# A change to a kernel

A Trainium2 kernel in raw Bass. Each change is traced through the code before it is run; then its result is given, and at the end why.

## The inputs

From the reference program:

~~~python
D_MODEL = 1024
BATCH = 1
SEQ = 512
DEPTH = 1
HEAD_DIM = 64
NSA_HEADS = 8
NSA_KV_HEADS = 2
SWA_HEADS = 8
SWA_KV_HEADS = 2
CMP_BLOCK = 32
CMP_STRIDE = 16
CMP_HIDDEN = 256
SLC_BLOCK = 64
N_SELECT = 16
NSA_WINDOW = 512
SWA_WINDOW = 128
Q_BLOCK = 128
RMS_EPS = 1e-6
NEG = -1e30
BIG = 1e30
NSA_WIDTH = NSA_HEADS * HEAD_DIM
SWA_WIDTH = SWA_HEADS * HEAD_DIM
KV_NSA = NSA_KV_HEADS * HEAD_DIM
KV_SWA = SWA_KV_HEADS * HEAD_DIM
SPLIT_SIZES = (NSA_WIDTH, 2 * KV_NSA, 2 * KV_NSA, 2 * KV_NSA, 3 * NSA_HEADS, NSA_WIDTH,
               SWA_WIDTH, 2 * KV_SWA, SWA_WIDTH, 2 * D_MODEL)
D_IN = sum(SPLIT_SIZES)
DEPTH_2 = 2
N_MIXERS = 2
N_A = (DEPTH_2 + 1) // 2
N_B = DEPTH_2 // 2
N_META = 16
EXPAND = 2
E_CONV = EXPAND * D_MODEL
CONV_WIDTH = 3
E_MLSTM = EXPAND * D_MODEL
N_HEADS = 4
DV = E_MLSTM // N_HEADS
DK = DV // 2
QK = N_HEADS * DK
CHUNK = 64
_drawn_inputs = setup_inputs
def setup_inputs(seed=0):
    out = dict(first_inputs(seed))
    for name, value in second_inputs(seed + 1).items():
        if name != "x":
            out[name + "_2"] = value
    return out
def setup_inputs(seed=0):
    import zlib
    import numpy as np
    out = dict(_drawn_inputs(seed))
    spreads = {}
    factors = {'b_ada': 2.928, 'pe_cmp_k': 45.209, 'pe_cmp_v': 8.0, 'mlstm_head_norm_w_2': 4.69}
    for name, (base, spread) in spreads.items():
        noise = np.random.default_rng([zlib.crc32(name.encode()), seed]).standard_normal(out[name].shape)
        drawn = base * np.exp(spread * noise) if base else spread * noise
        out[name] = __import__('jax').numpy.asarray(drawn.astype(out[name].dtype))
    for name, factor in factors.items():
        out[name] = (out[name] * factor).astype(out[name].dtype)
    return out
~~~

## The kernel

This version passes the check below. Parts that the changes do not touch are left out, as marked.

~~~python
import numpy as np
import concourse.bass as bass
from concourse import mybir
from concourse.alu_op_type import AluOpType as ALU
from contextlib import ExitStack
from dataclasses import dataclass
F32 = mybir.dt.float32
F32R = mybir.dt.float32r
ACT = mybir.ActivationFunctionType
AX = mybir.AxisListType
P = 128
D = 1024
KD = D // P
T1 = 512
META = 16
T2 = META + T1
EPS = 1e-6
NEG = -1e30
DH = 64
NH = 8
QT = T1 // P
NPAIR = NH // 2
CB, CS = 32, 16
NC = (T1 - CB) // CS + 1
# ... lines 25 to 27 left out
KE = 2 * D // P
CHUNK = 2048
TB1 = [(0, 0, T1)]
# ... lines 31 to 33 left out
N_PROJ, N_ATT, N_WO, N_OUT = 10, 16, 4, 4
N_CIN, N_COUT, N_MLSTM = 32, 8, 40
STAGES = dict(proj=N_PROJ, att=N_ATT, wo=N_WO, out=N_OUT,
              cin=N_CIN, cout=N_COUT, mlstm=N_MLSTM)
START = {}
for _stage in STAGES:
    START[_stage] = sum(list(STAGES.values())[:len(START)])
# ... lines 41 to 55 left out
class Own:
    def __init__(self, eng, sem):
        self.eng, self.sem, self.n, self.trip, self.per, self.entry = eng, sem, 0, 0, 0, 0
    def up(self, ins):
        ins.then_inc(self.sem, 1)
        self.n += 1
        return ins
    def settle(self):
        self.eng.wait_ge(self.sem, self.trip * self.per + self.n)
# ... lines 65 to 69 left out
def build(nc, wstream, w_ada, w_ada_gate, smalls, x_t, meta_t, out_t):
    ctx = ExitStack()
    with ctx:
        def sb(name, shape, dt=F32, stack=ctx, side="left"):
            return stack.enter_context(nc.sbuf_tensor(name, [P] + list(shape), dt, side=side))
        def psum(name, shape):
            return ctx.enter_context(nc.psum_tensor(name, [P] + list(shape), F32))
        def sem(name):
            return ctx.enter_context(nc.semaphore(name))
# ... lines 79 to 83 left out
        s_hi, s_lo, s_chunk = sem("chunk_hi"), sem("chunk_lo"), sem("chunk_done")
        s_small, s_x, s_const, s_out = sem("small_in"), sem("x_in"), sem("const"), sem("out_stored")
        s_ada = [sem(f"ada{i}") for i in range(N_ADA)]
        s_sum = sem("pool_sums")
        n0, n1, n2, n3, n4, hn = (norm_sems(n) for n in ("n0", "n1", "n2", "n3", "n4", "hn"))
# ... lines 89 to 95 stand in the diff
        s_cmp, s_cmp_out = sem("cmp_tokens"), sem("cmp_tokens_out")
        s_vt, s_vt_out = sem("values_turned"), sem("values_out")
        s_pair, s_scored, s_logits, s_max, s_exp = (sem(n) for n in ("pair_scalars", "scored", "logits", "maxima", "exps"))
        s_pt, s_pt_act, s_pt_dve = sem("prob_turned"), sem("prob_out_act"), sem("prob_out_dve")
# ... lines 100 to 106 stand in the diff
        s_cin_tile, s_cbc_out, s_conv_in = sem("cin_tile"), sem("conv_gates_out"), sem("conv_in_out")
        s_conv_th, s_conv, s_vhi, s_vlo = sem("conv_tanh_done"), sem("conv_done"), sem("conv_hi_done"), sem("conv_lo_done")
        s_conv_mul, s_hn_out = sem("conv_mul"), sem("hn_spread_out")
# ... lines 110 to 118 left out
        lin = [psum("lin0", [2, 512]), psum("lin1", [2, 512])]
        aux = [psum(f"aux{i}", [512]) for i in range(4)]
# ... lines 121 to 123 left out
        xhi = sb("x_hi", [KD, T2], F32R)
        xlo = sb("x_lo", [KD, T2], F32R)
        res = sb("residual", [KD, T2])
# ... lines 127 to 133 stand in the diff
        mask = sb("mask", [P])
        eps = sb("eps", [1])
        small_c = sb("small_inputs", [sum(n for _, n in SMALL)])
# ... lines 137 to 148 left out
        w2k = small_of("w_k2").rearrange("p (k n) -> p k n", k=2)
        w2v = small_of("w_v2").rearrange("p (k n) -> p k n", k=2)
        pe_c = small_of("pe").rearrange("p (s b) -> p s b", s=2)
# ... lines 152 to 158 stand in the diff
        dist_c = sb1("dist_c", [QT, 32])
        mod = sb1("mod", [24])
        scale_c = sb1("scale_c", [KD])
        gate = sb1("gates", [QT, 24])
        gcur = sb1("gates_pair", [2, QT, 3])
        slopes = sb1("slopes", [NH])
        scur = sb1("slopes_pair", [2])
        sinkcur = sb1("sinks_pair", [2])
        seen = sb1("cmp_seen", [1])
# ... lines 168 to 176 stand in the diff
        hid_tok = sb("cmp_hid_tok", [256], stack=stage_c)
        hid = sb("cmp_hid", [2, 2, 2 * NC], stack=stage_c)
        stage_a = ExitStack()
# ... lines 180 to 192 stand in the diff
        stage_d.close()
        stage_e = ExitStack()
        yhi = sb("y_hi", [KD, T1], F32R, stage_e, "right")
        ylo = sb("y_lo", [KD, T1], F32R, stage_e, "right")
        gate_w = sb("ada_gate", [2, CHUNK], stack=stage_e, side="right")
# ... lines 198 to 236 left out
        def _(eng):
            eng.dma_start(res[:, :, META:T2], x_t).then_inc(s_x, 16)
# ... lines 239 to 294 left out
        def group(t, half, col, stride, kts, outs, hi_of, lo_of, ks=None, before=None):
            ks = range(kts) if ks is None else ks
            n = 3 * ks[0]
            for k in ks:
                if before:
                    before(k)
                c0 = k * stride + col
                for w, x in ((whi, hi_of), (whi, lo_of), (wlo, hi_of)):
                    for o, (_, t0, cnt) in outs:
                        ins = t.matmul(o, w[half][:, c0:c0 + P], x(k, t0, cnt), start=(n == 0), stop=(n == 3 * kts - 1))
                    n += 1
            return ins
        def lin_outs(slot, tbs):
            return [(lin[slot][:, b, 0:n], (b, t0, n)) for b, t0, n in tbs]
        def x_hi(k, t0, n):
            return xhi[:, k, t0:t0 + n]
        def x_lo(k, t0, n):
            return xlo[:, k, t0:t0 + n]
# ... lines 313 to 316 left out
        def norm_add_dve(v, nm, k, n, tiles, at=0):
            v.wait_ge(nm.squared, at * tiles + (k + 1))
            if k == 1:
                v.tensor_tensor(ssum[:, 0:n], sq[:, 0, 0:n], sq[:, 1, 0:n], ALU.add).then_inc(nm.added, 1)
            elif k > 1:
                v.wait_ge(nm.added, at * (tiles - 1) + (k - 1))
                v.tensor_tensor(ssum[:, 0:n], ssum[:, 0:n], sq[:, k % 2, 0:n], ALU.add).then_inc(nm.added, 1)
# ... lines 324 to 326 left out
        def total_columns(t, src, tbs, bank_of, first=True, last=True):
# ... lines 328 to 330 left out
        def norm_total_pe(t, nm, tbs, tiles, at=0):
            t.wait_ge(nm.added, at * (tiles - 1) + (tiles - 1))
            total_columns(t, ssum, tbs, lambda j: aux[2]).then_inc(nm.total, 1)
        sum_banks = aux + [lin[0][:, 1, :]]
        def growing_totals_pe(t, nm, tbs, n):
            for k in range(KD):
                t.wait_ge(nm.squared, k + 1)
                total_columns(t, sq[:, k % 2, 0:n], tbs, lambda j: sum_banks[j], k == 0, k == KD - 1).then_inc(nm.added, 1)
        def grown_root_act(a, nm, tbs, width):
            a.wait_ge(nm.added, KD)
            for j, _, ln in token_tiles(tbs):
                ins = a.activation(rcol[0:ln, j:j + 1], sum_banks[j][0:ln, j:j + 1], ACT.Sqrt, bias=eps[0:ln, :],
                                   scale=1.0 / width)
# ... lines 344 to 346 left out
        def norm_root_act(a, nm, tbs, width, at=0):
            a.wait_ge(nm.total, at + 1)
            for rows_, c0, c1 in column_parts(tbs):
                ins = a.activation(rcol[0:rows_, c0:c1], aux[2][0:rows_, c0:c1], ACT.Sqrt, bias=eps[0:rows_, :],
                                   scale=1.0 / width)
            ins.then_inc(nm.root, 1)
        def norm_invert_dve(v, nm, tbs, at=0):
            v.wait_ge(nm.root, at + 1)
# ... lines 355 to 357 left out
        def norm_spread_pe(t, nm, tbs, at=0):
            t.wait_ge(nm.inverse, at + 1)
# ... lines 360 to 365 left out
        def norm_rstd_dve(v, own, nm, tbs):
            v.wait_ge(nm.spread, 1)
            for b, t0, n in tbs:
                own.up(v.tensor_copy(rstd[:, t0:t0 + n], aux[2 + b][:, 0:n]))
            own.settle()
# ... lines 371 to 387 stand in the diff
        PAIR = [(e * DH, e * DH + DH) for e in range(2)]
        @block.tensor
        def _(eng):
            def chunk_ready(first, i=0, per=0):
                eng.wait_ge(s_lo, i * per + (first + 1))
# ... lines 393 to 400 left out
            def project(c, first=False, between=None):
                at = PROJ_ORDER.index(c)
                chunk_ready(START["proj"] + c)
                for g in range(2):
                    if c == 8:
                        eng.wait_ge(s_q, g + 1)
                    elif not first:
                        eng.wait_ge(s_proj_out, 2 * (at - 1) + g + 1)
                    ins = group(eng, c % 2, g * P, 256, KD, lin_outs(g, TB1), x_hi, x_lo,
                                before=(lambda k: eng.wait_ge(s_xlo, k + 1)) if first and g == 0 else None)
                    ins.then_inc(s_chunk if g else s_proj, 1)
                    if g == 0 and between:
                        between()
            def compress(c, src, half):
                chunk_ready(START["proj"] + c)
                eng.wait_ge(s_cin_lo, src + 1)
# ... lines 417 to 421 left out
                ins.then_inc(s_chunk, 1)
            def turn_hidden(src):
                eng.wait_ge(s_hid_tok, src + 1)
                for j in range(2):
                    ins = eng.transpose(aux[2 + src][:, 64 * j:64 * j + 2 * NC], hid_tok[0:2 * NC, P * j:P * j + P],
                                        ident[0:2 * NC, 0:2 * NC])
                ins.then_inc(s_hidT, 1)
# ... lines 429 to 435 stand in the diff
            project(0, first=True)
            project(1)
            compress(2, 0, 0)
# ... lines 439 to 458 left out
            eng.wait_ge(s_cmp_out, 1)
# ... lines 460 to 465 left out
            for g in range(2):
                for j in range(2):
                    ins = eng.matmul(aux[1][0:NC, 128 + g * DH:128 + (g + 1) * DH], hid[:, 1, j, g * NC:(g + 1) * NC],
                                     w2v[:, j, :], start=(j == 0), stop=(j == 1))
            ins.then_inc(s_cmp, 1)
            chunk_ready(START["proj"] + 9)
# ... lines 472 to 505 stand in the diff
                    prob, prob_T = probs[e], probs_T[e]
                    c, g = divmod(s, 2)
                    if g == 0:
# ... lines 509 to 516 stand in the diff
                        eng.transpose(b[0][:, P * j:P * j + P], prob[:, P * j:P * j + P], ident[:])
                    for j in range(i + 1):
                        eng.transpose(b[1][:, P * j:P * j + P], prob[:, 512 + P * j:512 + P * j + P], ident[:])
                    eng.transpose(b[2][0:NC, 0:P], prob[:, 1024:1024 + NC], ident[:])
                    js = (1,) if i == 0 else (0, 1)
                    for j in js:
                        ins = eng.transpose(b[2][:, P + P * j:2 * P + P * j],
# ... lines 524 to 536 stand in the diff
                                       v_of(tile, j, e), start=(j == 0), stop=(j == i))
                    for j in js:
                        ins = eng.matmul(o[:, 3 * DH:4 * DH], prob_T[:, 1152 + P * j:1152 + P * j + P],
                                         v_of(V_B, i - 1 + j, e), start=(j == js[0]), stop=(j == 1))
# ... lines 541 to 559 stand in the diff
            chunk_ready(START["out"])
            for j in range(2):
                eng.wait_ge(s_wo_out, 15 + j)
                w_out_tile(j, range(KD - 1), lambda k: eng.wait_ge(s_ylo, k + 1))
            for j in range(2):
                w_out_tile(j, range(KD - 1, KD), lambda k: eng.wait_ge(s_ylo, k + 1)).then_inc(s_chunk if j else s_out_tile, 1)
            for j in range(2, KD):
# ... lines 567 to 569 left out
                w_out_tile(j).then_inc(s_chunk if j % 2 else s_out_tile, 1)
# ... lines 571 to 580 left out
            with eng.bass.Fori(0, 8, 1, engines=[eng.engine]) as ii:
                for c in range(4):
                    chunk_ready(START["cin"] + c, ii, 4)
                    for g in range(2):
# ... lines 585 to 587 left out
                        else:
                            eng.wait_ge(s_conv_in, ii * 4 + ({0: -1, 1: 0, 4: 1, 5: 2}[j] + CREDIT))
                        ins = group(eng, c % 2, g * P, 256, KD, lin_outs(g, TB2), x_hi, x_lo,
                                    before=(lambda k: eng.wait_ge(s_ulo, k + 1)) if j == 0 else None)
                        ins.then_inc(s_chunk if g else s_cin_tile, 1)
            with eng.bass.Fori(0, 2, 1, engines=[eng.engine]) as ii:
                for c in range(4):
                    chunk_ready(START["cout"] + c, ii, 4)
                    if c < 2:
                        eng.wait_ge(s_conv_in, 31 + c + CREDIT)
                    eng.wait_ge(s_cout, ii * 4 + (c - 1 + CREDIT))
                    group(eng, c % 2, 0, P, KE, lin_outs(c % 2, TB2), lambda k, t0, n: vhi[:, k, t0:t0 + n],
                          lambda k, t0, n: vlo[:, k, t0:t0 + n],
                          before=(lambda k: eng.wait_ge(s_vlo, k + 1) if k >= KE - 2 else None) if c == 0 else None
                          ).then_inc(s_chunk, 1)
# ... lines 603 to 611 left out
            eng.wait_ge(n3.added, KD + CREDIT)
            total_columns(eng, ssum, TB2, lambda j: aux[2]).then_inc(n3.total, 1)
            norm_spread_pe(eng, n3, TB2)
            with eng.bass.Fori(0, LH, 1, engines=[eng.engine]) as ii:
# ... lines 616 to 690 left out
                for j in range(2, KD):
                    if j == 4:
                        chunk_ready(START["mlstm"] + 9, ii, 10)
                    eng.wait_ge(s_mlo_out, ii * 8 + (j - 1 + CREDIT))
                    out_tile(j).then_inc(s_chunk if j % 4 == 3 else s_mlo_tile, 1)
# ... lines 696 to 698 left out
        def _(eng):
# ... lines 700 to 702 left out
            for k in range(KD):
# ... lines 704 to 707 left out
                act(sq[:, k % 2, 0:T1], res[:, k, META:T2], ACT.Square).then_inc(n0.squared, 1)
            eng.wait_ge(s_const, 21)
            grown_root_act(eng, n0, TB1, D)
            eng.dma_start(res[:, :, 0:META], meta_t).then_inc(s_x, 16)
# ... lines 712 to 730 stand in the diff
                if c in (5, 8):
# ... lines 732 to 738 stand in the diff
                    keys, w0 = P * (i + 1), 1056 + (P if i == 0 else 0)
                    eng.wait_ge(s_max, ii * 8 + (s + 1))
                    spans = [(1024, 1024 + NC), (0, keys), (512, 512 + keys), (w0, 1313)]
                    for x, (p0, p1) in enumerate(spans):
                        ins = act(probs[e][:, p0:p1], probs[e][:, p0:p1], ACT.Exp, bias=nmaxs[:, e, x:x + 1],
                                  accum_out=prob_ss[:, e, x:x + 1])
                    ins.then_inc(s_exp, 1)
                for s in range(2 * QT):
# ... lines 747 to 753 left out
                    keys = P * (i + 1)
                    act(probs_T[e][:, 0:keys], att_banks(e)[0][:, 0:keys], ACT.Copy).then_inc(s_pt_act, 1)
                    if s + 1 < 2 * QT:
                        exps(s + 1)
                    if g == 1:
                        eng.wait_ge(s_chunk, ii * 4 + (START["att"] + c + 1))
                    else:
                        eng.wait_ge(s_att, ii * 4 + (c + 1))
                    src = lin[g][:, 0, 0:T1]
                    if c == 0:
# ... lines 764 to 779 stand in the diff
                    k = 2 * c + m
                    eng.wait_ge(s_y, k + 1)
                    act(yhi[:, k, :], tmp[:, 1, 0:T1], ACT.Copy).then_inc(s_yhi, 1)
            eng.dma_start(res[:, :, META:T2], x_t).then_inc(s_x, 16)
            for c in range(N_OUT):
# ... lines 785 to 788 left out
                for g in range(2):
# ... lines 790 to 792 left out
                    else:
                        eng.wait_ge(s_chunk, START["out"] + c + 1)
                    if j >= 2:
                        eng.wait_ge(n1.added, max(j - 2, 1))
                    act(sq[:, g, 0:T1], lin[g][:, 0, 0:T1], ACT.Square, scale=0.5).then_inc(n1.squared, 1)
                    act(m_a[:, j, :], lin[g][:, 0, 0:T1], ACT.Copy, scale=0.5).then_inc(s_out_out, 1)
            norm_root_act(eng, n1, TB1, D)
            for k in range(KD):
                eng.wait_ge(s_x1, k + 1)
                act(xhi[:, k, :], res[:, k, :], ACT.Copy, scale=norm_c[:, 0, k:k + 1]).then_inc(s_uhi, 1)
                if k >= 2:
                    eng.wait_ge(n2.added, k - 1)
                act(sq[:, k % 2, :], res[:, k, :], ACT.Square).then_inc(n2.squared, 1)
            grown_root_act(eng, n2, TB2, D)
            with eng.bass.Fori(0, 8, 1, engines=[eng.engine]) as ii:
                for c in range(4):
                    u = c // 2
                    chunk_lands_and_splits(eng, START["cin"] + c + 1, ii, 4)
                    if c % 2 == 0:
                        for g, dst in ((0, cb), (1, cc)):
                            if g == 1:
                                eng.wait_ge(s_chunk, ii * 4 + (START["cin"] + c + 1))
                            else:
                                eng.wait_ge(s_cin_tile, ii * 4 + (c + 1))
                            eng.wait_ge(s_conv, ii * 2 + (u + CREDIT))
# ... lines 818 to 820 left out
                    else:
                        eng.wait_ge(s_conv_in, ii * 4 + (2 * u + 2 + CREDIT))
                        act(sq[:, 0, :], cz[:], ACT.Tanh, scale=0.5).then_inc(s_conv_th, 1)
                        eng.wait_ge(s_conv, ii * 2 + (u + 1 + CREDIT))
                        act(vhi[:, bass.ds(ii * 2 + u, 1), :].rearrange("p a n -> p (a n)"), tmp[:, u, :],
                            ACT.Copy).then_inc(s_vhi, 1)
            with eng.bass.Fori(0, 2, 1, engines=[eng.engine]) as ii:
                for c in range(4):
                    chunk_lands_and_splits(eng, START["cout"] + c + 1, ii, 4)
                    eng.wait_ge(s_cout, ii * 4 + (c + 1 + CREDIT))
                    r = bass.ds(ii * 4 + c, 1)
                    eng.wait_ge(n3.added, ii * 4 + (c - 1 + CREDIT))
                    act(sq[:, c % 2, :], res[:, r, :].rearrange("p a n -> p (a n)"), ACT.Square).then_inc(n3.squared, 1)
                    act(xhi[:, r, :].rearrange("p a n -> p (a n)"), res[:, r, :].rearrange("p a n -> p (a n)"),
                        ACT.Copy, scale=norm_c[:, 1, r]).then_inc(s_mhi, 1)
# ... lines 836 to 906 left out
        def _(eng):
            own = Own(eng, s_own)
            tt, ts, stt, copy = eng.tensor_tensor, eng.tensor_scalar, eng.scalar_tensor_tensor, eng.tensor_copy
            def move(out, src):
                return ts(out, src, 1.0, None, ALU.mult)
            def flat(ap):
                return ap.rearrange("p a n -> p (a n)")
            eng.sem_inc(s_o, CREDIT)
            eng.sem_inc(s_oT_out, CREDIT)
            eng.sem_inc(s_conv_in, CREDIT)
            eng.sem_inc(s_conv, CREDIT)
            eng.sem_inc(s_cout, CREDIT)
            eng.sem_inc(s_mlo_out, CREDIT)
            eng.wait_ge(s_small, 16)
            for half in range(2):
                ks = slice(half * KD // 2, (half + 1) * KD // 2)
                copy(wg_hi[:, ks, :], wg[:, ks, :]).then_inc(s_wg, 1)
            eng.wait_ge(s_wg, 2)
            tt(wg_lo[:], wg[:], wg_hi[:].bitcast(F32), ALU.subtract).then_inc(s_wg, 1)
# ... lines 926 to 956 left out
            def low(k):
                eng.wait_ge(s_xhi, k + 1)
                stt(xlo[:, k, 0:T1], tmp[:, k % 2, 0:T1], mod[:, k:k + 1], xhi[:, k, 0:T1].bitcast(F32),
                    ALU.add, ALU.subtract).then_inc(s_xlo, 1)
# ... lines 961 to 968 left out
            low(KD - 1)
            def copy_out(c, between=None):
                at = PROJ_ORDER.index(c)
                for g in range(2):
                    if g:
# ... lines 974 to 982 stand in the diff
                    eng.wait_ge(s_cin_lo, src)
# ... lines 984 to 990 stand in the diff
                            ins = tt(cin[r * DH:(r + 1) * DH, 8 * a1:8 * a1 + 8, g, :], rows_of[:, r, :, a1:a1 + NC],
                                     emb[:, r, 8 * a1:8 * a1 + 8].unsqueeze(2).to_broadcast([DH, 8, NC]), ALU.add)
                            if (g, r, a1) != (1, 1, 1):
                                own.up(ins)
                ins.then_inc(s_cin, 1)
                eng.wait_ge(s_cin_hi, src + 1)
# ... lines 997 to 1003 stand in the diff
                    ALU.mult).then_inc(s_hid_tok, 1)
            def hidden_turned(src):
# ... lines 1006 to 1011 stand in the diff
            compression_input(1)
            values_turned(0)
# ... lines 1014 to 1022 stand in the diff
            eng.wait_ge(s_const, 21)
            own.up(ts(gate[:, 0, 0:NH], gate[:, 0, 0:NH], seen[:], None, ALU.mult))
            hidden(1)
            copy_out(8, lambda: hidden_turned(1))
            eng.wait_ge(s_cmp, 2)
            ts(vct[0:NC, :, :].rearrange("p g d -> p (g d)"), aux[1][0:NC, 128:256], 0.5, None, ALU.mult).then_inc(s_cmp_out, 1)
            values_turned(2)
            own.settle()
            with eng.bass.Fori(0, NPAIR, 1, engines=[eng.engine]) as ii:
                for e in range(2):
                    move(scur[:, e:e + 1], slopes[:, bass.ds(ii + 4 * e, 1)])
                    move(sinkcur[:, e:e + 1], sink_c[:, bass.ds(ii + 4 * e, 1)])
# ... lines 1035 to 1038 left out
                def maxima(s):
                    i, e = divmod(s, 2)
                    b, prob = att_banks(e), probs[e]
                    keys, k0, w0 = P * (i + 1), max(0, P * (i - 1)), (P if i == 0 else 0)
                    eng.wait_ge(s_scored, ii * 8 + (s + 1))
# ... lines 1044 to 1049 left out
                    copy(prob[:, 1312:1313], sinkcur[:, e:e + 1]).then_inc(s_logits, 1)
                    eng.wait_ge(s_logits, ii * 8 + (s + 1))
                    spans = [(1024, 1024 + NC), (0, keys), (512, 512 + keys), (1056 + w0, 1313)]
                    for x, (p0, p1) in enumerate(spans):
                        ins = eng.tensor_reduce(nmaxs[:, e, x:x + 1], prob[:, p0:p1], AX.X, ALU.max, negate=True)
# ... lines 1055 to 1062 stand in the diff
                    i, e = divmod(s, 2)
                    b, prob_T, coef = att_banks(e), probs_T[e], coefs[:, e, :]
                    keys, w0 = P * (i + 1), (P if i == 0 else 0)
# ... lines 1066 to 1068 left out
                    copy(prob_T[:, 512:512 + keys], b[1][:, 0:keys]).then_inc(s_pt_dve, 1)
                    eng.wait_ge(s_exp, ii * 8 + (s + 1))
                    eng.reciprocal(coef, prob_ss[:, e, :]).then_inc(s_recip, 1)
                    eng.wait_ge(s_recip, ii * 16 + (2 * s + 1))
# ... lines 1073 to 1078 stand in the diff
                    o_a, o_b = o_tok[:, i % 2, 0, es], o_tok[:, i % 2, 1, es]
                    ts(o_a, o[:, 0:DH], coef[:, 0:1], None, ALU.mult)
                    ts(o_b, o[:, 3 * DH:4 * DH], coef[:, 3:4], None, ALU.mult).then_inc(s_opart, 1)
                    eng.wait_ge(s_opart, ii * 16 + (2 * s + 1))
                    stt(o_a, o[:, DH:2 * DH], coef[:, 1:2], o_a, ALU.mult, ALU.add).then_inc(s_opart, 1)
                    eng.wait_ge(s_opart, ii * 16 + (2 * s + 2))
                    stt(o_a, o[:, 2 * DH:3 * DH], coef[:, 2:3], o_a, ALU.mult, ALU.add).then_inc(s_o, 1)
                    c, g = divmod(s, 2)
                    if c == 0:
                        eng.wait_ge(s_z_th, ii * 2 + (g + 1))
                        stt(flat(zz[:, g, bass.ds(ii, 1), :]), tmp[:, g, 0:T1], 1.0, lin[g][:, 0, :],
                            ALU.add, ALU.mult).then_inc(s_z_out, 1)
# ... lines 1091 to 1121 stand in the diff
                tt(tmp[:, 1, 0:T1], tmp[:, 0, 0:T1], sq[:, 0, 0:T1], ALU.add).then_inc(s_y, 1)
                eng.wait_ge(s_yhi, k + 1)
                tt(ylo[:, k, :], tmp[:, 1, 0:T1], yhi[:, k, :].bitcast(F32), ALU.subtract).then_inc(s_ylo, 1)
# ... lines 1125 to 1136 left out
            def low_u(k):
                eng.wait_ge(s_uhi, k + 1)
                stt(xlo[:, k, :], res[:, k, :], norm_c[:, 0, k:k + 1], xhi[:, k, :].bitcast(F32),
                    ALU.mult, ALU.subtract).then_inc(s_ulo, 1)
            for k in range(KD):
# ... lines 1142 to 1145 left out
                tt(res[:, k, META:T2], res[:, k, META:T2], tmp[:, k % 2, 0:T1], ALU.add).then_inc(s_x1, 1)
# ... lines 1147 to 1155 left out
            tt(wm_lo[:], wm[:], wm_hi[:].bitcast(F32), ALU.subtract).then_inc(s_wm, 1)
            with eng.bass.Fori(0, 8, 1, engines=[eng.engine]) as ii:
                own.enter(ii, 12)
                for u in range(2):
# ... lines 1160 to 1165 left out
                    eng.wait_ge(s_conv_in, ii * 4 + (2 * u + 1 + CREDIT))
# ... lines 1167 to 1176 left out
                    eng.wait_ge(s_chunk, ii * 4 + (START["cin"] + 2 * u + 2))
# ... lines 1178 to 1347 left out
def lay_out(i):
# ... lines 1349 to 1359 left out
    q_a, kv3, g_n, z_a, q_b, kv_b, z_b, m_a, m_b = np.split(win, [512, 1280, 1304, 1816, 2328, 2584, 3096, 4120], axis=1)
# ... lines 1361 to 1374 left out
    wo = [chunks(pairs(i[n][0], 0), 256) for n in ('w_o_nsa', 'w_o_swa')]
# ... lines 1376 to 1421 left out
~~~

## The check

Each version is built for the chip and then run in the instruction-level simulator with its race detector on. The run must end, and the outputs must be finite and agree with the reference within bounds. A version can fail by a data race, a semaphore race, a deadlock, NaN or inf, wrong values, a read of memory that it has not written, or a refusal by the build. The simulator fills memory that was never written with NaN and refuses most reads of bytes that still belong to an earlier tile.

## Change 1, to the kernel above

~~~diff
--- before.py
+++ after.py
@@ -89,7 +89,8 @@
         s_own = sem("vector_own")
         s_wg, s_ada_sum, s_ada_tot = sem("gate_weights_split"), sem("ada_summed"), sem("ada_total")
         s_xn, s_xhi, s_xlo = sem("x_normed"), sem("x_hi_done"), sem("x_lo_done")
-        s_proj, s_proj_out, s_q = sem("proj_tile"), sem("proj_out"), sem("queries_out")
+        s_proj, s_proj_out = sem("proj_tile"), sem("proj_out")
+        s_khi, s_qhi, s_q = sem("keys_hi_done"), sem("queries_hi_done"), sem("queries_out")
         s_cin, s_cin_hi, s_cin_lo = sem("cmp_in"), sem("cmp_in_hi_done"), sem("cmp_in_lo_done")
         s_cmp_th, s_hid_tok, s_hidT, s_hid = sem("cmp_tanh"), sem("hidden_tokens"), sem("hidden_turned"), sem("hidden_out")
         s_gates, s_gate_th, s_gatesT, s_gates_out = sem("gates"), sem("gates_tanh"), sem("gates_turned"), sem("gates_out")
@@ -100,7 +101,7 @@
         s_recip, s_pv, s_opart, s_o = sem("reciprocals"), sem("weighted"), sem("output_parts"), sem("outputs")
         s_oT, s_oT_out = sem("outputs_turned"), sem("outputs_turned_out")
         s_att, s_z_th, s_z_out, s_tile_out = sem("att_tile"), sem("z_tanh"), sem("z_out"), sem("att_tile_out")
-        s_og, s_og_hi, s_og_lo = sem("gated"), sem("gated_hi"), sem("gated_lo")
+        s_og_hi, s_og_lo = sem("gated_hi"), sem("gated_lo")
         s_wo, s_wo_out, s_y, s_yhi, s_ylo = sem("wo_tile"), sem("wo_out"), sem("y"), sem("y_hi_done"), sem("y_lo_done")
         s_out_tile, s_out_out, s_gate_sum, s_gate_tot = (sem(n) for n in ("out_tile", "out_out", "ada_gate_summed", "ada_gate_total"))
         s_x1, s_uhi, s_ulo = sem("x1"), sem("u_hi"), sem("u_lo")
@@ -127,7 +128,13 @@
         ident = sb("ident", [P])
         ones = sb("ones", [P])
         tmp = sb("tmp", [2, T2])
+        stage_b = ExitStack()
+        sb("squares_used", [T2 + 272], stack=stage_b)
+        kct_hi, kct_lo = (sb(f"kc_T_{part}", [2, NC + 1], F32R, stage_b) for part in ("hi", "lo"))
+        stage_b.close()
         sq = sb("squares", [2, T2])
+        k_lo_b = sb("keys_lo_swa", [2, T2], F32R, stage_b)
+        stage_b.close()
         ssum = sb("square_sum", [T2])
         rstd = sb("rstd", [T2])
         rcol = sb("rstd_columns", [len(STILES)])
@@ -152,7 +159,8 @@
         one, stage_c, stage_d = ExitStack(), ExitStack(), ExitStack()
         def sb1(name, shape, dt=F32):
             return sb(name, shape, dt, one)
-        K_C, V_C, K_S, V_S, K_W, V_W, Q_B, K_B, V_B = 4, 5, 6, 7, 8, 9, 10, 14, 15
+        V_S, V_W, V_B = range(3)
+        K_S, K_W, K_B = range(3)
         o_tok = sq[:, :, 0:2 * P].rearrange("p a (x d) -> p a x d", x=2)
         dist = sb1("dist", [T1])
         dist_w = sb1("dist_w", [2 * P])
@@ -168,9 +176,7 @@
         nmaxs = sb1("neg_max", [2, 4])
         prob_ss = sb1("prob_sum", [2, 4])
         coefs = sb1("coef", [2, 4])
-        kct = sb1("kc_T", [2 * NC])
         vct = sb1("vc_tok", [2, DH])
-        Q_HEADS = K_C
         wg_hi = sb("w_gate_hi", [KD, 24], F32R, stage_c)
         wg_lo = sb("w_gate_lo", [KD, 24], F32R, stage_c)
         cmp_th = sb("cmp_th", [256], stack=stage_c)
@@ -180,13 +186,19 @@
         ada_w = sb("ada_shift_scale", [N_ADA, CHUNK], stack=stage_a, side="right")
         ada_acc = sb("ada_sums", [CHUNK], stack=stage_a, side="right")
         stage_a.close()
-        proj = sb("proj", [16, T1], stack=stage_d, side="right")
+        values = sb("values", [3, T1], stack=stage_d, side="right")
+        k_hi = sb("keys_hi_twice", [3, 2, T1], F32R, stage_d, "right")
+        k_lo_sw = sb("keys_lo_twice", [2, 2, T1], F32R, stage_d, "right")
+        q_parts = sb("queries_hi_lo", [2, 2, T1], F32R, stage_d, "right")
+        stage_c_right = ExitStack()
+        cmp_kv = sb("cmp_kv", [2, T1], stack=stage_c_right, side="right")
+        cin = sb("cmp_in", [CB // 2, 2, NC], stack=stage_c_right, side="right")
+        cin_hi = [sb(f"cmp_in_hi{s}", [CB // 2, 2, NC], F32R, stage_c_right, "right") for s in range(2)]
+        cin_lo = [sb(f"cmp_in_lo{s}", [CB // 2, 2, NC], F32R, stage_c_right, "right") for s in range(2)]
+        stage_c_right.close()
+        stage_c.close()
         probs = [sb(f"prob{i}", [1316], stack=stage_d, side="right") for i in range(2)]
         probs_T = [sb(f"prob_T{i}", [1408], stack=stage_d, side="right") for i in range(2)]
-        cin = sb("cmp_in", [CB // 2, 2, NC], stack=stage_c)
-        cin_hi = [sb(f"cmp_in_hi{s}", [CB // 2, 2, NC], F32R, stage_c) for s in range(2)]
-        cin_lo = [sb(f"cmp_in_lo{s}", [CB // 2, 2, NC], F32R, stage_c) for s in range(2)]
-        stage_c.close()
         zz = sb1("z", [2, NPAIR, T1])
         m_a = sb1("merge_a", [KD, T1])
         m_b = res
@@ -371,17 +383,23 @@
         v_banks = [lin[0][:, 1, :], lin[1][:, 1, :], aux[0]]
         def att_banks(e):
             return (aux[0], aux[1], aux[2]) if e == 0 else (aux[3], lin[0][:, 1, :], lin[1][:, 1, :])
+        def wo_bank(k, x):
+            return aux[x] if k == 1 else lin[x][:, 0, :]
         def turn_bank(i):
             return aux[1] if i < QT - 1 else lin[0][:, 1, :]
         def v_of(tile, j, e):
-            return proj[:, tile, P * j + e * DH:P * j + (e + 1) * DH]
-        CHUNK_TILE = {0: K_C, 1: K_S, 3: K_W, 8: K_B}
+            return values[:, tile, P * j + e * DH:P * j + (e + 1) * DH]
+        KEYS = {1: K_S, 3: K_W, 8: K_B}
+        VALUES = {1: V_S, 3: V_W, 8: V_B}
         PROJ_ORDER = [0, 1, 3, 5, 8]
         V_TILES = (V_S, V_W, V_B)
         KBLOCKS = [(s0, ln, max(s0 - META, 0)) for s0, ln in STILES]
         NST = len(STILES)
         gbuf = [tmp[:, 1, 0:T1], sq[:, 0, 0:T1]]
         U_COL = 300
+        def k_lo(t, e):
+            return k_lo_b[:, e, 0:T1] if t == K_B else k_lo_sw[:, t, e, :]
+        OG_ORDER = [k for k in range(KD) if k % NPAIR < NPAIR - 1] + [NPAIR - 1, KD - 1]
         CREDIT = 2
         def h_bank(x):
             return aux[(x + 2) % 4]
@@ -429,7 +447,7 @@
             def turn_values(s, last_chunk=False):
                 eng.wait_ge(s_proj_out, (4, 6, 8)[s])
                 for i in range(QT):
-                    ins = eng.transpose(v_banks[s][:, P * i:P * i + P], proj[:, V_TILES[s], P * i:P * i + P], ident[:])
+                    ins = eng.transpose(v_banks[s][:, P * i:P * i + P], values[:, V_TILES[s], P * i:P * i + P], ident[:])
                     if i == 0 and last_chunk:
                         ins.then_inc(s_chunk, 1)
                 ins.then_inc(s_vt, 1)
@@ -472,34 +490,33 @@
             turn_values(2, last_chunk=True)
             eng.wait_ge(s_cmp_out, 2)
             eng.wait_ge(s_vt_out, 3)
-            with eng.bass.Fori(0, NPAIR, 1, engines=[eng.engine]) as ii:
-                def scores(s):
-                    i, e = divmod(s, 2)
-                    lo, hi = PAIR[e]
-                    b = att_banks(e)
-                    keys, k0 = P * (i + 1), max(0, P * (i - 1))
-                    eng.wait_ge(s_o, ii * 8 + (s - 1 + CREDIT))
-                    if e == 0:
-                        eng.wait_ge(s_oT_out, ii * 4 + (i - 1 + CREDIT))
-                    if s == 0:
-                        eng.wait_ge(s_q, 2)
-                        eng.wait_ge(s_tile_out, ii * 6 + CREDIT)
-                    if s == 1:
-                        eng.wait_ge(s_oT_out, ii * 4 + CREDIT)
-                    qa = proj[lo:hi, K_C, P * i:P * i + P]
-                    qb = proj[lo:hi, V_C, P * i:P * i + P]
-                    eng.matmul(b[0][:, 0:keys], qa, proj[lo:hi, K_S, 0:keys], start=True, stop=True)
-                    eng.matmul(b[1][:, 0:keys], qa, proj[lo:hi, K_W, 0:keys], start=True, stop=True)
-                    eng.matmul(b[2][:, 0:NC], qa, kct[lo:hi, e * NC:(e + 1) * NC], start=True, stop=True)
-                    w0 = 32 + (P if i == 0 else 0)
-                    eng.matmul(b[2][:, w0:w0 + keys - k0], qb, proj[lo:hi, K_B, k0:keys], start=True,
-                               stop=True).then_inc(s_scored, 1)
+            def scores(s, ii):
+                i, e = divmod(s, 2)
+                b = att_banks(e)
+                keys, k0 = P * (i + 1), max(0, P * (i - 1))
+                eng.wait_ge(s_o, ii * 8 + (s - 1 + CREDIT))
+                if e == 0:
+                    eng.wait_ge(s_oT_out, ii * 4 + (i - 1 + CREDIT))
+                if s == 0:
+                    eng.wait_ge(s_q, ii * 2 + 2)
+                if s == 1:
+                    eng.wait_ge(s_oT_out, ii * 4 + CREDIT)
+                qs = slice(P * i, P * i + P)
+                w0 = 32 + (P if i == 0 else 0)
+                for out, x, high, low in (
+                        (b[0][:, 0:keys], 0, k_hi[:, K_S, e, 0:keys], k_lo(K_S, e)[:, 0:keys]),
+                        (b[1][:, 0:keys], 0, k_hi[:, K_W, e, 0:keys], k_lo(K_W, e)[:, 0:keys]),
+                        (b[2][:, 0:NC + 1], 0, kct_hi[:, e, :], kct_lo[:, e, :]),
+                        (b[2][:, w0:w0 + keys - k0], 1, k_hi[:, K_B, e, k0:keys], k_lo(K_B, e)[:, k0:keys])):
+                    for part in (high, low):
+                        ins = eng.matmul(out, q_parts[:, x, e, qs], part, start=(part is high), stop=(part is low))
+                ins.then_inc(s_scored, 1)
+            def pair(ii, last):
                 def turn_outputs(i):
                     eng.wait_ge(s_o, ii * 8 + (2 * i + 2 + CREDIT))
                     for x in range(2):
                         ins = eng.transpose(turn_bank(i)[:, P * x:P * x + P], o_tok[:, i % 2, x, :], ident[:])
                     ins.then_inc(s_oT, 1)
-                scores(0)
                 for s in range(2 * QT):
                     i, e = divmod(s, 2)
                     b = att_banks(e)
@@ -509,8 +526,8 @@
                         chunk_ready(START["att"] + c, ii, 4)
                     if s in (2, 3):
                         eng.wait_ge(s_z_out, ii * 2 + (s - 1))
-                    else:
-                        eng.wait_ge(s_tile_out, ii * 6 + (s + 1 if s < 2 else s - 3 + CREDIT))
+                    elif s >= 4:
+                        eng.wait_ge(s_tile_out, ii * 4 + (s - 3))
                     group(eng, c % 2, g * P, 256, KD, lin_outs(g, TB1), x_hi, x_lo, ks=range(KD // 2))
                     eng.wait_ge(s_exp, ii * 8 + (s + 1))
                     for j in range(i + 1):
@@ -524,13 +541,13 @@
                                             prob[:, 1056 + P * j:1056 + P * j + P], ident[:])
                     ins.then_inc(s_pt, 1)
                     if s + 1 < 2 * QT:
-                        scores(s + 1)
+                        scores(s + 1, ii)
                     group(eng, c % 2, g * P, 256, KD, lin_outs(g, TB1), x_hi, x_lo,
                           ks=range(KD // 2, KD)).then_inc(s_chunk if g else s_att, 1)
                     eng.wait_ge(s_pt_act, ii * 8 + (s + 1))
                     eng.wait_ge(s_pt_dve, ii * 8 + (s + 1))
                     o = b[0]
-                    eng.matmul(o[:, 0:DH], prob_T[0:NC, 1024:1152], vct[0:NC, e, :], start=True, stop=True)
+                    eng.matmul(o[:, 0:DH], prob_T[:, 1024:1152], vct[:, e, :], start=True, stop=True)
                     for x, tile in ((0, V_S), (1, V_W)):
                         for j in range(i + 1):
                             eng.matmul(o[:, DH * (x + 1):DH * (x + 2)], prob_T[:, 512 * x + P * j:512 * x + P * j + P],
@@ -541,19 +558,35 @@
                     ins.then_inc(s_pv, 1)
                     if e == 0 and i:
                         turn_outputs(i - 1)
+                if not last:
+                    scores(0, ii + 1)
                 turn_outputs(QT - 1)
-            eng.wait_ge(s_tile_out, 6 * NPAIR + CREDIT)
-            for c in range(N_WO):
+            scores(0, 0)
+            with eng.bass.Fori(0, NPAIR - 1, 1, engines=[eng.engine]) as ii:
+                pair(ii, False)
+            pair(NPAIR - 1, True)
+            eng.wait_ge(s_tile_out, 4 * NPAIR)
+            eng.wait_ge(s_q, 2 * NPAIR + 2)
+            def wo_tile(c, m, x, ks=None):
+                return group(eng, c % 2, x * 1024 + m * P, 256, 4, [(wo_bank(2 * c + m, x)[:], TB1[0])],
+                             lambda k, t0, n: x_hi(4 * x + k, t0, n), lambda k, t0, n: x_lo(4 * x + k, t0, n), ks)
+            chunk_ready(START["wo"])
+            for n, k in enumerate(OG_ORDER):
+                eng.wait_ge(s_og_lo, n + 1)
+                for m in range(2):
+                    ins = wo_tile(0, m, k // 4, ks=[k % 4])
+                    if k % 4 == 3:
+                        ins.then_inc(s_chunk if m and k == KD - 1 else s_wo, 1)
+            for c in range(1, N_WO):
                 chunk_ready(START["wo"] + c)
                 for m in range(2):
                     for x in range(2):
                         j = 4 * c + 2 * m + x
-                        if j >= 2:
+                        if c > 1 or m:
                             eng.wait_ge(s_wo_out, j - 1)
-                        ins = group(eng, c % 2, x * 1024 + m * P, 256, 4, lin_outs(x, TB1),
-                                    lambda k, t0, n, x=x: x_hi(4 * x + k, t0, n), lambda k, t0, n, x=x: x_lo(4 * x + k, t0, n),
-                                    before=(lambda k, x=x: eng.wait_ge(s_og_lo, 4 * x + k + 1)) if j < 2 else None)
-                        ins.then_inc(s_chunk if m and x else s_wo, 1)
+                        else:
+                            eng.wait_ge(s_wo_out, x + 1)
+                        wo_tile(c, m, x).then_inc(s_chunk if m and x else s_wo, 1)
             def w_out_tile(j, ks=None, before=None):
                 return group(eng, (j // 2) % 2, (j % 2) * P, 256, KD, lin_outs(j % 2, TB1),
                              lambda k, t0, n: yhi[:, k, t0:t0 + n], lambda k, t0, n: ylo[:, k, t0:t0 + n], ks, before)
@@ -712,19 +745,28 @@
             for k in range(KD):
                 eng.wait_ge(s_xn, k + 1)
                 act(xhi[:, k, 0:T1], tmp[:, k % 2, 0:T1], ACT.Identity, bias=mod[:, k:k + 1]).then_inc(s_xhi, 1)
+            def query_high_parts(g):
+                for e, (p0, p1) in enumerate(PAIR):
+                    ins = act(q_parts[p0:p1, g, e, :], lin[g][p0:p1, 0, :], ACT.Copy, scale=DH ** -0.5)
+                ins.then_inc(s_qhi, 1)
             for c in range(N_PROJ):
                 chunk_lands_and_splits(eng, START["proj"] + c + 1)
                 if c in (1, 2):
                     eng.wait_ge(s_cin, c)
                     act(cin_hi[c - 1][:], cin[:], ACT.Copy).then_inc(s_cin_hi, 1)
+                if c in KEYS:
+                    eng.wait_ge(s_proj, PROJ_ORDER.index(c) + 1)
+                    for e, (p0, p1) in enumerate(PAIR):
+                        for half in range(2):
+                            ins = act(k_hi[half * DH:(half + 1) * DH, KEYS[c], e, :], lin[0][p0:p1, 0, :], ACT.Copy)
+                    ins.then_inc(s_khi, 1)
                 if c == 6:
-                    eng.wait_ge(s_cin, 2)
                     for g in range(2):
                         if g == 0:
                             eng.wait_ge(s_proj, 4)
                         else:
                             eng.wait_ge(s_chunk, START["proj"] + 6)
-                        act(proj[:, Q_HEADS + g, :], lin[g][:, 0, 0:T1], ACT.Copy, scale=DH ** -0.5).then_inc(s_q, 1)
+                        query_high_parts(g)
                 if c == 7:
                     eng.wait_ge(s_gates, 1)
                     act(sq[0:24, 0, 0:T1], aux[0][0:24, :], ACT.Tanh, scale=0.5).then_inc(s_gate_th, 1)
@@ -732,7 +774,6 @@
                     src = c // 8
                     eng.wait_ge(s_chunk, START["proj"] + c)
                     act(cmp_th[0:2 * NC, :], aux[2 + src][0:2 * NC, 0:256], ACT.Tanh, scale=0.5).then_inc(s_cmp_th, 1)
-            eng.sem_inc(s_tile_out, CREDIT)
             with eng.bass.Fori(0, NPAIR, 1, engines=[eng.engine]) as ii:
                 def exps(s):
                     i, e = divmod(s, 2)
@@ -764,16 +805,18 @@
                         act(tmp[:, g, 0:T1], src, ACT.Tanh, scale=0.5).then_inc(s_z_th, 1)
                     elif c == 3:
                         eng.wait_ge(s_scored, ii * 8 + 8)
-                        act(proj[:, Q_HEADS + g, :], src, ACT.Copy, scale=DH ** -0.5).then_inc(s_tile_out, 1)
+                        query_high_parts(g)
                     else:
                         dst = m_a[:, bass.ds(ii * 2 + g, 1), :] if c == 1 else m_b[:, bass.ds(ii * 2 + g, 1), META:T2]
                         act(dst.rearrange("p a n -> p (a n)"), src, ACT.Tanh, scale=0.5).then_inc(s_tile_out, 1)
             for c in range(2):
                 eng.wait_ge(s_pv, 8 * NPAIR)
                 eng.dma_start(gate_w[:, c, :], w_ada_gate[c, :, :]).then_inc(s_ada[c], 16)
-            for k in range(KD):
-                eng.wait_ge(s_og, k + 1)
-                act(xhi[:, k, 0:T1], tmp[:, k % 2, 0:T1], ACT.Copy).then_inc(s_og_hi, 1)
+            eng.wait_ge(s_chunk, START["wo"])
+            for k in OG_ORDER:
+                x, pr = divmod(k, NPAIR)
+                eng.wait_ge(s_oT_out, 4 * (NPAIR if pr == NPAIR - 1 else NPAIR - 1) + CREDIT)
+                act(xhi[:, k, 0:T1], zz[:, x, pr, :], ACT.Copy).then_inc(s_og_hi, 1)
             for c in range(N_WO):
                 chunk_lands_and_splits(eng, START["wo"] + c + 1)
                 for m in range(2):
@@ -974,9 +1017,24 @@
                         eng.wait_ge(s_chunk, START["proj"] + c + 1)
                     else:
                         eng.wait_ge(s_proj, at + 1)
-                    copy(proj[:, CHUNK_TILE[c] + g, :], lin[g][:, 0, :]).then_inc(s_proj_out, 1)
+                    if g == 0 and c in KEYS:
+                        eng.wait_ge(s_khi, KEYS[c] + 1)
+                        for e, (p0, p1) in enumerate(PAIR):
+                            for o0, o1 in PAIR:
+                                ins = tt(k_lo(KEYS[c], e)[o0:o1, :], lin[0][p0:p1, 0, :],
+                                         k_hi[p0:p1, KEYS[c], e, :].bitcast(F32), ALU.subtract)
+                    else:
+                        ins = copy(values[:, VALUES[c], :] if c else cmp_kv[:, g, :], lin[g][:, 0, :])
+                    ins.then_inc(s_proj_out, 1)
                     if g == 0 and between:
                         between()
+            def query_low_parts(g, at):
+                eng.wait_ge(s_qhi, at)
+                for e, (p0, p1) in enumerate(PAIR):
+                    o0, o1 = PAIR[1 - e]
+                    ins = stt(q_parts[o0:o1, g, e, :], lin[g][p0:p1, 0, :], DH ** -0.5, q_parts[p0:p1, g, e, :].bitcast(F32),
+                              ALU.mult, ALU.subtract)
+                ins.then_inc(s_q, 1)
             def compression_input(src):
                 if src:
                     eng.wait_ge(s_cin_hi, src)
@@ -984,7 +1042,7 @@
                 eng.wait_ge(s_proj_out, 2)
                 for g in range(2):
                     gs = slice(g * DH, (g + 1) * DH)
-                    rows_of = proj[gs, K_C + src, :].rearrange("p (j a r) -> p r a j", a=8, r=2)
+                    rows_of = cmp_kv[gs, src, :].rearrange("p (j a r) -> p r a j", a=8, r=2)
                     emb = pe_c[gs, src, :].rearrange("p (a r) -> p r a", r=2)
                     for r in range(2):
                         for a1 in range(2):
@@ -997,7 +1055,7 @@
                 tt(cin_lo[src][:], cin[:], cin_hi[src][:].bitcast(F32), ALU.subtract).then_inc(s_cin_lo, 1)
             def values_turned(s):
                 eng.wait_ge(s_vt, s + 1)
-                copy(proj[:, V_TILES[s], :], v_banks[s][:, 0:T1]).then_inc(s_vt_out, 1)
+                copy(values[:, V_TILES[s], :], v_banks[s][:, 0:T1]).then_inc(s_vt_out, 1)
             def hidden(src):
                 eng.wait_ge(s_cmp_th, src + 1)
                 stt(hid_tok[0:2 * NC, :], cmp_th[0:2 * NC, :], 1.0, aux[2 + src][0:2 * NC, 0:256], ALU.add,
@@ -1006,6 +1064,8 @@
                 eng.wait_ge(s_hidT, src + 1)
                 copy(hid[:, src, :, :], aux[2 + src][:, 0:128].rearrange("p (j n) -> p j n", j=2)[:, :, 0:2 * NC]
                      ).then_inc(s_hid, 1)
+            for zero in (vct[:].rearrange("p g d -> p (g d)"), probs_T[0][:, 1024:1152], probs_T[1][:, 1024:1152]):
+                own.up(eng.memset(zero, 0.0))
             copy_out(0)
             compression_input(0)
             copy_out(1)
@@ -1014,9 +1074,16 @@
             copy_out(3)
             values_turned(1)
             hidden(0)
+            for g in range(2):
+                query_low_parts(g, g + 1)
             hidden_turned(0)
             eng.wait_ge(s_cmp, 1)
-            ts(kct[:], aux[1][:, 0:2 * NC], 0.5, None, ALU.mult).then_inc(s_cmp_out, 1)
+            kc_raw = aux[1][:, 0:2 * NC].rearrange("p (g j) -> p g j", g=2)
+            for part in (kct_hi, kct_lo):
+                own.up(ts(part[:, :, NC:NC + 1], ones[:, 0:2].unsqueeze(2), 0.0, None, ALU.mult))
+            own.up(ts(kct_hi[:, :, 0:NC], kc_raw, 0.5, None, ALU.mult))
+            own.settle()
+            stt(kct_lo[:, :, 0:NC], kc_raw, 0.5, kct_hi[:, :, 0:NC].bitcast(F32), ALU.mult, ALU.subtract).then_inc(s_cmp_out, 1)
             eng.wait_ge(s_gatesT, 1)
             ts(gate[:].rearrange("p i b -> p (i b)"), aux[1][:, 0:24 * QT], 0.5, 0.5, ALU.mult, ALU.add).then_inc(s_gates_out, 1)
             eng.wait_ge(s_gates_out, 1)
@@ -1055,8 +1122,11 @@
                     ins.then_inc(s_max, 1)
                 def outputs_turned(i):
                     eng.wait_ge(s_oT, ii * 4 + (i + 1))
+                    if i == 0:
+                        eng.wait_ge(s_z_out, ii * 2 + 2)
                     for x in range(2):
-                        ins = move(flat(proj[:, bass.ds(ii + Q_B * x, 1), P * i:P * i + P]), turn_bank(i)[:, P * x:P * x + P])
+                        z = flat(zz[:, x, bass.ds(ii, 1), P * i:P * i + P])
+                        ins = stt(z, z, 0.5, turn_bank(i)[:, P * x:P * x + P], ALU.mult, ALU.mult)
                     ins.then_inc(s_oT_out, 1)
                 maxima(0)
                 for s in range(2 * QT):
@@ -1073,6 +1143,8 @@
                     tt(coef[:, 0:3], coef[:, 0:3], gcur[:, e, i, :], ALU.mult).then_inc(s_recip, 1)
                     if s + 1 < 2 * QT:
                         maxima(s + 1)
+                    if s >= 6:
+                        query_low_parts(s - 6, ii * 2 + (s - 3))
                     eng.wait_ge(s_pv, ii * 8 + (s + 1))
                     eng.wait_ge(s_recip, ii * 16 + (2 * s + 2))
                     o, es = b[0], slice(e * DH, (e + 1) * DH)
@@ -1091,31 +1163,26 @@
                     if e == 0 and i:
                         outputs_turned(i - 1)
                 outputs_turned(QT - 1)
-            eng.wait_ge(s_tile_out, 6 * NPAIR + CREDIT)
+            eng.wait_ge(s_tile_out, 4 * NPAIR)
             eng.wait_ge(s_oT_out, 4 * NPAIR + CREDIT)
             def low_og(k):
                 eng.wait_ge(s_og_hi, k + 1)
-                tt(xlo[:, k, 0:T1], tmp[:, k % 2, 0:T1], xhi[:, k, 0:T1].bitcast(F32), ALU.subtract).then_inc(s_og_lo, 1)
+                x, pr = divmod(OG_ORDER[k], NPAIR)
+                tt(xlo[:, OG_ORDER[k], 0:T1], zz[:, x, pr, :], xhi[:, OG_ORDER[k], 0:T1].bitcast(F32), ALU.subtract).then_inc(s_og_lo, 1)
             for k in range(KD):
-                x, pr = divmod(k, NPAIR)
-                if k >= 2:
-                    eng.wait_ge(s_og_lo, k - 1)
-                stt(tmp[:, k % 2, 0:T1], zz[:, x, pr, :], 0.5, proj[:, Q_B * x + pr, :], ALU.mult, ALU.mult).then_inc(s_og, 1)
-                if k:
-                    low_og(k - 1)
-            low_og(KD - 1)
+                low_og(k)
             eng.wait_ge(s_og_lo, KD)
             for k in range(KD):
                 c, m = divmod(k, 2)
-                eng.wait_ge(s_wo, 3 * c + 2 * m + 1)
+                eng.wait_ge(s_wo, 3 * c + (2 * m + 1 if c else m + 1))
                 if k:
                     eng.wait_ge(s_y, k)
-                stt(tmp[:, 0, 0:T1], m_a[:, k, :], 1.0, lin[0][:, 0, :], ALU.add, ALU.mult).then_inc(s_wo_out, 1)
+                stt(tmp[:, 0, 0:T1], m_a[:, k, :], 1.0, wo_bank(k, 0)[:], ALU.add, ALU.mult).then_inc(s_wo_out, 1)
                 if m:
                     eng.wait_ge(s_chunk, START["wo"] + c + 1)
                 else:
-                    eng.wait_ge(s_wo, 3 * c + 2)
-                stt(sq[:, 0, 0:T1], m_b[:, k, META:T2], 1.0, lin[1][:, 0, :], ALU.add, ALU.mult).then_inc(s_wo_out, 1)
+                    eng.wait_ge(s_wo, 3 * c + (2 if c else 3))
+                stt(sq[:, 0, 0:T1], m_b[:, k, META:T2], 1.0, wo_bank(k, 1)[:], ALU.add, ALU.mult).then_inc(s_wo_out, 1)
                 eng.wait_ge(s_wo_out, 2 * k + 2)
                 if k:
                     eng.wait_ge(s_ylo, k)
~~~

### Trace

1. The diff, in order:
   - New sems `s_khi`, `s_qhi`; `s_og` removed.
   - `kct_hi/lo` laid under `sq`; `k_lo_b` laid under `ssum`/`rstd`.
   - `proj` replaced by `values`, `k_hi`, `k_lo_sw`, `q_parts`, `cmp_kv`; `cin*` move right, under `probs`.
   - `wo_bank`, `OG_ORDER` added.
   - PE: `scores(s, ii)` with hi/lo matmuls, `scores(0, ii+1)` before the last turn, 3 looped pairs plus one static, `wo` chunk 0 by k.
   - ACT: `query_high_parts`, `k_hi` copies, `xhi` from `zz`.
   - DVE: key and query low parts, memsets, kct split, in-place `zz` gating, `low_og`, new `s_wo` counts.

2. Left overlays. `squares_used` is 528+272 = 800 words, then two kct tensors of 2·32 = 64, ending at 928 of `sq`'s 1056. `o_tok` covers words 0..255 and 528..783; the gate tanh covers 0..511. No attention access printed reaches 800..927. The n0 squares did, but PE totals read them before `rstd` existed, and the kct write waits `s_cmp` >= 1, far later. `k_lo_b` is 1056 words, exactly `ssum`+`rstd`; it is written at `copy_out(8)`, after normalisation. Closed.

3. Right overlays, offsets in words from the top: `values` 0..1535, `k_hi` ..4607, `k_lo_sw` ..6655, `q_parts` ..8703, `probs` ..11343, `probs_T` ..14159. The `cmp_kv`/`cin*` block spans 8704..14687. The memsets of `probs_T[x][:, 1024:1152]` run before `copy_out(0)` and land on bytes that `cin_hi`/`cin_lo` later overwrite (0: about 11600..11727, inside `cin_hi0`/`cin_hi1`; 1: inside `cin_lo0`). Does that break the widened `prob_T[:, 1024:1152]` x `vct[:, e, :]`? Rows 31..127 then hold finite compression parts. `vct` was zeroed in full and only rows 0..30 are rewritten, so the products are zero. The ACT write to `cin_hi` comes after `s_cin`, which DVE raises after the memset, so the writes are ordered. The value is right; the ownership of those bytes is the one residual doubt.

4. `gate_w` lies at 8192..12287, so it meets `q_parts` words 0..511, which are `[g=0, e=0]`. Its DMA waits `s_pv` >= 32. Could DVE still be writing there? The last g=0 low part is at s=6 of pair 3; the s=7 `s_pt_dve` copy follows it on DVE, and PE waits for that before the last PV. The Trainium skill calls the VectorE queue strict FIFO. The s=7 low part touches g=1 only, outside the overlap. Closed.

5. Key split. ACT writes both halves of `k_hi[..., e, :]` from `lin[0][p0:p1]`; DVE subtracts using rows p0:p1, one PSUM and one SBUF input at equal start, into both halves of `k_lo`. `s_khi` waits are 1, 2, 3 for chunks 1, 3, 8; `s_proj` waits 2, 3, 5 match `PROJ_ORDER`. DVE reads `lin[0]` only after ACT has finished, so there is no bank collision. Chunk 8: ACT takes keys before `cmp_th`; `hidden(1)` needs `cmp_th`, while `s_proj` 5 comes from the g=0 group before any `between`. No cycle in the printed lines.

6. Query split. `q_parts[:, x, e]` holds the high part in head e's half and the low part in the other; against doubled `k_hi` then `k_lo` the K=128 products sum all four terms. `kct` needs doubled rows too: the old `kct[:]` read all 128 rows and used group e at half e, so `w_k2` must carry 128 columns with the weights in both halves; the `lay_out` line is omitted. Column 31 is zeroed from `ones` times 0, and `b[2]` columns 0..31 stop short of 32. `own.settle()` precedes the `kct_lo` read of `kct_hi`. `ones` is ordered through ACT's `s_const` 21 wait and n0's root.

7. `s_q` counts: 2 initially, then 2 per pair, total 10 = 2·4+2. `scores(0, ii)` waits 2ii+2: 2, 4, 6, 8. DVE waits `s_qhi` 2ii+3 at s=6 and 2ii+4 at s=7. Before overwriting, ACT waits `s_scored` 8ii+8; `scores(7)` is issued at PE's s=6 before the second group half, whose `s_att` ACT needs. DVE runs `maxima(7)` before waiting, so `exps(7)` is free to run. Initially, DVE waits for both query tiles before `hidden_turned(0)`; a cycle would need PE to want `s_hid` before chunk 5 ends, and those PE lines (439-458) are omitted. Not shown as a fault.

8. Early `scores(0, ii+1)`: it writes aux 0, 1, 2. It waits `s_o` 8ii+9, meaning 7 outputs, so s=6 has been read from aux[0]. It waits `s_oT_out` 4ii+5, meaning 3 turns, so aux[1] is drained. The last turn uses `lin[0][:, 1, :]`, and `scores(1)` waits 4(ii+1)+2. `s_q` 2ii+4 comes from DVE at s=7 before its `s_pv` wait, so no ring forms. The same `s_q` wait replaces the removed `s_tile_out` guard on `lin[0]` and `lin[1]` for s=0, 1.

9. `s_tile_out` is now 4 per pair: s=4..7 wait 4ii+1..4ii+4, final 16. The group tile reuse matches: s=6 needs c=2's g=0, count 4ii+3. For s=2, 3 the `s_z_out` wait stands.

10. Gating in place: `outputs_turned` waits `s_z_out` 2ii+2 once, then scales `zz` by 0.5 and the PSUM turn, the same product as the removed `stt`. ACT's `xhi` writes wait `s_chunk` 26 (10+16), so attention reads of `xhi` are over, and `s_oT_out` 14 or 18. `xlo` is overwritten only after `s_og_hi`, hence after that too.

11. `wo`: order 0,1,2,4,5,6,3,7. Each x sees ks 0..3 in order, start at n=0 and stop at n=11, in four separate banks, so no group clears another's bits. `s_wo` 1, 2 come from k=3 and 3 from k=7, m=0; the last raises `s_chunk`. DVE waits 1, 3, 2, then chunk 27: matched. For c=1, m=0 waits `s_wo_out` x+1 and m=1 waits 5+x, the reads of k=2. Aux[0..1] are free after `s_oT_out` 18 behind `s_og_lo`.

12. Every counted wait closes. The riskiest new access is `gate_w`'s DMA over `q_parts`, closed by `s_pt_dve` before the last PV. Residual risk lies in the `prob_T` bytes last written through `cin` and in omitted PE lines. The forecast is a pass.

Verdict before the run: it passes the check (chance of passing: 79 in 100).

### Result

The version read memory that it had not written, or went out of bounds.

~~~text
RuntimeError: Attempt to read data for sbuf tensor prob_T0 (id: 63) accessed memory that's potentially conflicting with
  - cmp_in_hi0 (line 74, 
~~~

## Trying a fix

Step 3 left this fault as a doubt: `prob_T0` rows 31..127, columns 1024..1151, still belong to `cmp_in_hi0` when PE reads them. The message is cut there. `prob_T1` shares the slip over `cmp_in_lo0`. Both memsets must follow the last compression matmul, which `hidden(1)` already awaits through `s_cmp_th`.

~~~diff
--- before.py
+++ after.py
@@ -1065,6 +1065,5 @@
                 copy(hid[:, src, :, :], aux[2 + src][:, 0:128].rearrange("p (j n) -> p j n", j=2)[:, :, 0:2 * NC]
                      ).then_inc(s_hid, 1)
-            for zero in (vct[:].rearrange("p g d -> p (g d)"), probs_T[0][:, 1024:1152], probs_T[1][:, 1024:1152]):
-                own.up(eng.memset(zero, 0.0))
+            own.up(eng.memset(vct[:].rearrange("p g d -> p (g d)"), 0.0))
             copy_out(0)
             compression_input(0)
@@ -1091,4 +1090,6 @@
             own.up(ts(gate[:, 0, 0:NH], gate[:, 0, 0:NH], seen[:], None, ALU.mult))
             hidden(1)
+            for x in range(2):
+                own.up(eng.memset(probs_T[x][:, 1024:1152], 0.0))
             copy_out(8, lambda: hidden_turned(1))
             eng.wait_ge(s_cmp, 2)
~~~

`s_cmp_th` 2 follows the `s_chunk` count that ends both compressions, so the zeros reclaim the bytes after every `cin_hi` and `cin_lo` read. The last `own.settle()` before the pair loop covers both memsets, and the total of `s_own` is unchanged. No wait is added, and the moved increments go to `s_own`, which only DVE awaits, in `own.settle()` after it has issued them, so no new ring forms. What remains is a later fault that the early stop hid, in the split scores, `zz` gating or `wo` counts. Chance of passing: 83 in 100.

The patched version passed the check.

The pass confirms that zeroing after the compressions removes the refused read; the patched version was not run on a chip. The patch cures the fault: rows 31..127 now hold real zeros, and no part of the change is given up. Columns 1024..1039 of `prob_T0` lie in `cmp_in_hi1`, not `cmp_in_hi0`. "Both memsets must follow the last compression matmul" is too strong: the `prob_T1` columns overlie only `cmp_in_lo0`, spent after the first compression. That the wait before `hidden(1)` covers every compression read rests partly on left-out lines: the remaining `compress` calls are not printed, and only ACT's `s_chunk` wait before it reads their result shows it.

## Why change 1 failed

The rule that decides the case stands in the check's text: the simulator refuses most reads of bytes that still belong to an earlier tile, and it refused this matmul's read although the values there are finite.

Before the change the matmul read only `prob_T[0:NC, 1024:1152]`, and the `cin` tiles lay on the left side, away from `probs_T`.

On a chip the failing version should give the same sum, because the stale values are finite and meet zero rows of `vct`. That follows from the code and is not run; only the checker objects.

The trace in hindsight. Step 3 went wrong at the close. It put the memset "inside `cin_hi0`/`cin_hi1`", saw that the `cin` writes come later, and then argued "The value is right; the ownership of those bytes is the one residual doubt."

The check's own text decides that doubt. The early memsets in `for zero in (...)`, the later copy into `cin_hi` and the full-height `prob_T[:, 1024:1152]` were enough to forecast the refusal. Step 12 repeated the doubt, wrongly ranked `gate_w`'s DMA as the riskiest new access, and still forecast a pass.

Step 4 is incomplete: `gate_w` at 8192..12287 also covers `probs` and part of `prob_T0`, not only `q_parts`. The wait on `s_pv` for `8 * NPAIR` covers those reads, so its conclusion stands, and the patched version passed with that DMA unchanged. The counts recomputed in steps 7 to 9 hold.

To carry over. When a change zeroes part of a tile early so that a wider matmul can read it, list every overlaid tile written between the memset and the read; this checker judges the last owner of the bytes, so a zero on the other operand does not excuse the read.
